# A change to a kernel

A Trainium2 kernel in Tile. Each change is traced through the code before it is run; then its result is given, and at the end why.

## The inputs

From the reference program:

~~~python
D_MODEL = 1024
BATCH = 1
SEQ = 256
DEPTH = 2
GRID_W = 64
CTX_LEN = 256
N_MOD = 9
RMS_EPS = 1e-6
GN_EPS = 1e-6
D_FF = 2816
NA_HEADS = 8
NA_HEAD_DIM = 64
NA_WIDTH = NA_HEADS * NA_HEAD_DIM
WIN_R = 8
WIN_C = 16
HY_WIDTH = D_MODEL - NA_WIDTH
HY_BANDS = 8
HY_EMB = 1 + 2 * HY_BANDS
HY_ORDER = 64
HY_TARGET = 1e-2
HY_FAST_PCT = 0.3
HY_SLOW_PCT = 1.5
EVEN_IN = 3 * NA_WIDTH + 3 * HY_WIDTH
EVEN_CAT = NA_WIDTH + HY_WIDTH
RET_HEADS = 4
RET_KEY_DIM = D_MODEL // RET_HEADS
RET_VAL_DIM = 2 * RET_KEY_DIM
RET_QK = RET_HEADS * RET_KEY_DIM
RET_V = RET_HEADS * RET_VAL_DIM
RET_IN = 2 * RET_QK + 2 * RET_V
RET_CHUNK = 128
ROPE_BASE = 10000.0
kernel_name = "hybrid_na_hyena_retention_dit"
~~~

The reference program's inputs, by name, type and shape:

~~~text
x: float32 [1, 256, 1024]
c: float32 [1, 1024]
ctx: float32 [1, 256, 1024]
c_ctx: float32 [1024]
w_mod: float32 [2, 1024, 9216]
b_mod: float32 [2, 9216]
norm_gain: float32 [2, 3, 1024]
ffn_a_in: float32 [2, 1024, 5632]
ffn_a_out: float32 [2, 2816, 1024]
ffn_b_in: float32 [2, 1024, 5632]
ffn_b_out: float32 [2, 2816, 1024]
even_in: float32 [1, 1024, 3072]
even_out: float32 [1, 1024, 1024]
na_q_gain: float32 [1, 64]
na_k_gain: float32 [1, 64]
na_rpb: float32 [1, 8, 15, 31]
hy_conv_w: float32 [1, 3, 1536]
hy_conv_b: float32 [1, 1536]
hy_fw1: float32 [1, 17, 64]
hy_fb1: float32 [1, 64]
hy_fw2: float32 [1, 64, 64]
hy_fb2: float32 [1, 64]
hy_fw3: float32 [1, 64, 64]
hy_fb3: float32 [1, 64]
hy_fw4: float32 [1, 64, 1024]
hy_freq: float32 [1, 64]
hy_bias: float32 [1, 512]
ret_in: float32 [1, 1024, 6144]
ret_out: float32 [1, 2048, 1024]
ret_logit_f: float32 [1, 4]
ret_logit_b: float32 [1, 4]
~~~

## The kernel

This version passes the check below. Parts that the changes do not touch are left out, as marked.

~~~python
import math
from contextlib import ExitStack
import numpy as np
import concourse.bass as bass
import concourse.tile as tile
from concourse import mybir
F32 = mybir.dt.float32
F32R = mybir.dt.float32r
BF16 = mybir.dt.bfloat16
AF = mybir.ActivationFunctionType
ALU = mybir.AluOpType
AX = mybir.AxisListType
P = 128
D = 1024
KB = D // P
L = 256
TOK = 2 * L
DFF = 2816
NJ = DFF // P
NH = NJ // 2
EPS = 1e-6
MAGIC = 12582912.0
LOG_SET = "natural_log_exp_and_others"
WSLOT = NH * P
C_GAIN = 0
C_BMOD = C_GAIN + 48
C_C2 = C_BMOD + 144
C_CONV = C_C2 + 16
C_QKG = C_CONV + 48
# ... lines 30 to 35 left out
C_ID = C_LOGIT + 8
C_ONE = C_ID + P
C_BLK = C_ONE + P
C_N = C_BLK + P
def _mod_order():
    return [(0, i) for i in range(2, 9)] + [(1, i) for i in range(9)]
# ... lines 42 to 56 stand in the diff
    def page(shape=None, dt=F32, name="page"):
        tag = free.pop(0)
        low[0] = min(low[0], len(free))
        t = pagep.tile(shape or [P, TOK], dt, tag=tag, name=name)
        held[id(t)] = (tag, t)
        return t
    def drop(*ts):
        for t in ts:
            free.append(held.pop(id(t))[0])
    def ps(shape=None, name="ps"):
        return psp.tile(shape or [P, 512], F32, tag="ps", name=name)
    def act(out, in_, func, **k):
        S.activation(out=out, in_=in_, func=func, **k)
    def f(ap):
        return ap.bitcast(F32)
    cst = one.tile([P, C_N], F32, name="cst")
    ident = cst[:, C_ID:C_ID + P]
    ones = cst[:, C_ONE:C_ONE + P]
    blk = cst[:, C_BLK:C_BLK + P]
    epst = one.tile([P, 1], F32, name="epst")
    scb = one.tile([P, 2, D], F32, name="scb")
    junk = one.tile([P, D], BF16, name="junk")
    MOD = [one.tile([P, 9, KB, 2], F32, name=f"mod{l}") for l in range(2)]
    gst = [one.tile([P, KB, 2], F32, name=f"gs{i}") for i in range(2)]
# ... lines 81 to 101 left out
    def w_dma():
        i = wpos["dma"]
        if i >= len(worder):
            return
        ap, n = worder[i]
        t = wraw.tile([P, WSLOT], F32, tag="raw", name="raw")
        SY.dma_start(out=t[:, :n], in_=ap)
        raws[i] = t
        wpos["dma"] += 1
    def w_split():
# ... lines 112 to 118 left out
        hi = whl.tile([P, WSLOT], F32R, tag="hi", name="whi")
        lo = whl.tile([P, WSLOT], F32R, tag="lo", name="wlo")
        act(hi[:, :n], t[:, :n], AF.Copy)
        V.tensor_tensor(out=lo[:, :n], in0=t[:, :n], in1=f(hi[:, :n]), op=ALU.subtract)
# ... lines 123 to 129 stand in the diff
        wpos["get"] += 1
        return hls.pop(i)
    def mm3(o, w, c0, c1, x, x0, x1, start, stop):
        T.matmul(o, lhsT=w[0][:, c0:c1], rhs=x[0][:, x0:x1], start=start, stop=False)
        T.matmul(o, lhsT=w[0][:, c0:c1], rhs=x[1][:, x0:x1], start=False, stop=False)
        T.matmul(o, lhsT=w[1][:, c0:c1], rhs=x[0][:, x0:x1], start=False, stop=stop)
# ... lines 136 to 142 left out
        t = modp.tile([P, D], F32, tag="wm", name="wm")
        SY.dma_start(out=t, in_=I["wmt"][n])
        mtile[n] = t
        mpos["dma"] += 1
    def mod_step(n=1):
        for _ in range(n):
# ... lines 149 to 153 left out
            l, idx, b = mlist[i]
            t = mtile.pop(i)
            bcol = cst[:, C_BMOD + l * 72 + idx * 8 + b:C_BMOD + l * 72 + idx * 8 + b + 1]
            for s in range(1 if (l == 1 and idx >= 5) else 2):
                V.tensor_tensor_reduce(out=junk, in0=t, in1=scb[:, s, :], scale=1.0, scalar=bcol,
                                       op0=ALU.mult, op1=ALU.add,
                                       accum_out=MOD[l][:, idx, b, s:s + 1])
            mpos["get"] += 1
            m_dma()
# ... lines 163 to 168 stand in the diff
    def xs(s, m):
# ... lines 170 to 195 stand in the diff
        drop(acc[s])
        return p
    def norm_chain(s, p):
# ... lines 199 to 215 stand in the diff
        V.scalar_tensor_tensor(out=gst[n % 2][:, :, :ns], in0=MOD[l][:, 3 * n + 1, :, :ns], scalar=1.0,
                               in1=gcol(l, n).unsqueeze(2).to_broadcast([P, KB, ns]),
                               op0=ALU.add, op1=ALU.mult)
# ... lines 219 to 221 left out
        V.tensor_scalar(out=gate[:, :, :ns], in0=MOD[l][:, 3 * n + 2, :, :ns], scalar1=1.0 if n == 1 else 0.5, scalar2=None,
                        op0=ALU.mult)
    H = []
    def h_alloc():
        H.clear()
        for k in range(KB):
            H.append((page(dt=F32R, name="hhi"), page(dt=F32R, name="hlo")))
    def h_free():
        for a in H:
            drop(*a)
        H.clear()
    def hdst(s, k):
        return H[k][0][:, s * L:(s + 1) * L], H[k][1][:, s * L:(s + 1) * L]
# ... lines 235 to 240 stand in the diff
        def stream(self, s):
            p = norm_mm(s)
# ... lines 243 to 251 stand in the diff
            for k in range(lo, hi):
                wt = w[k // per]
# ... lines 254 to 321 stand in the diff
            mm3(p[:, n0:n1], w, k * P, (k + 1) * P, H[k], n0, n1, k == 0, k == KB - 1)
        return p
    def split_to(src, hi, lo):
        act(hi, src, AF.Copy)
        V.tensor_tensor(out=lo, in0=src, in1=f(hi), op=ALU.subtract)
    def ffn(l, n, norm_in, norm_out, lat_only=False):
        w = L if lat_only else TOK
        for h in range(2):
            Gt = []
            def evac(pa, pb):
                sg = page([P, w], name="sg")
                act(sg, pa[:, :w], AF.Silu)
                V.tensor_tensor(out=sg, in0=sg, in1=pb[:, :w], op=ALU.mult)
                g = (page([P, w], F32R, "ghi"), page([P, w], F32R, "glo"))
                split_to(sg, g[0], g[1])
                drop(sg)
# ... lines 338 to 344 stand in the diff
            for j in range(j0, NH):
# ... lines 346 to 352 stand in the diff
                set_gate(l, n)
# ... lines 354 to 397 stand in the diff
            if i == 0:
                T.matmul(p[:64, :L], lhsT=cst[:17, C_FW1:C_FW1 + 64], rhs=cst[:17, C_EMB:C_EMB + L],
                         start=True, stop=True)
            else:
                c0 = C_FW2 if i == 1 else C_FW3
                T.matmul(p[:64, :L], lhsT=cst[:64, c0:c0 + 64], rhs=h, start=True, stop=True)
                drop(h)
            a = page([64, L], name="fa")
            n = page([64, L], name="fn")
            V.tensor_scalar(out=a, in0=p[:64, :L], scalar1=cst[:64, C_FB + 1 + i:C_FB + 2 + i], scalar2=freq,
# ... lines 408 to 419 stand in the diff
            pf = ps(name="pff"), ps(name="pfb")
            for j in range(2):
                T.matmul(pf[j], lhsT=h[:, i * P:(i + 1) * P], rhs=fw4[j], start=True, stop=True)
            hf = page(name="hf")
            hb = page(name="hb")
            V.tensor_tensor(out=hf, in0=pf[0], in1=win[i], op=ALU.mult)
            V.tensor_tensor(out=hb, in0=pf[1], in1=win[i], op=ALU.mult)
            V.tensor_tensor(out=hs[i], in0=hf, in1=hb, op=ALU.add)
            V.tensor_tensor(out=hd[i], in0=hb, in1=hf, op=ALU.subtract)
# ... lines 429 to 436 stand in the diff
                for tb in range(2):
# ... lines 438 to 457 stand in the diff
            pv = p.rearrange("p (s t) -> p s t", s=2)
            col = [cst[:, C_CONV + i * 12 + cb:C_CONV + i * 12 + cb + 1] for i in range(4)]
            act(u.rearrange("p s t -> p (s t)"), p, AF.Identity, scale=col[1], bias=col[3])
            V.scalar_tensor_tensor(out=u[:, :, 1:], in0=pv[:, :, :L - 1], scalar=col[0], in1=u[:, :, 1:],
                                   op0=ALU.mult, op1=ALU.add)
# ... lines 463 to 505 stand in the diff
            rsqrt(y, pss, 1.0 / 64, TOK)
# ... lines 507 to 579 stand in the diff
            q, k = qk[0][b], qk[1][b]
            bias = page([P, 2, 256], name="bias")
            SY.dma_start(out=bias, in_=I["rpb"][h])
# ... lines 583 to 613 left out
        def attend(h, prs, prc, po):
            r = slice(64 * (h % 2), 64 * (h % 2) + 64)
            pt = [page([P, 2, 256], name="pt") for _ in range(2)]
            for qb in range(2):
# ... lines 618 to 620 left out
                for i in range(2):
                    dst = pt[i][:, :, qb * P:(qb + 1) * P]
# ... lines 623 to 632 left out
            for kb in range(4):
                T.matmul(po[r, :L], lhsT=vt[kb][:, h * 64:(h + 1) * 64], rhs=pt[kb // 2][:, kb % 2, :],
                         start=kb == 0, stop=kb == 3)
            for kb in range(2):
# ... lines 637 to 661 stand in the diff
        xl = cst[:, C_LOGIT:C_LOGIT + 8]
        V.tensor_scalar(out=t8[0], in0=xl, scalar1=-1.0, scalar2=None, op0=ALU.mult)
        V.tensor_tensor(out=t8[0], in0=xl, in1=t8[0], op=ALU.max)
        act(t8[1], t8[0], AF.Exp, scale=-1.0)
        V.tensor_scalar(out=t8[0], in0=t8[1], scalar1=2.0, scalar2=None, op0=ALU.add)
        V.reciprocal(out=t8[0], in_=t8[0])
        V.tensor_tensor(out=t8[1], in0=t8[1], in1=t8[0], op=ALU.mult)
        V.tensor_tensor(out=t8[2], in0=t8[1], in1=t8[1], op=ALU.mult)
# ... lines 670 to 673 left out
        V.tensor_tensor(out=t8[0], in0=t8[0], in1=t8[1], op=ALU.mult)
        V.tensor_scalar(out=t8[3], in0=xl, scalar1=-1.0, scalar2=0.0, op0=ALU.mult, op1=ALU.max)
        V.scalar_tensor_tensor(out=t8[0], in0=t8[0], scalar=2.0, in1=t8[3], op0=ALU.mult, op1=ALU.add)
        V.tensor_scalar(out=lg, in0=t8[0], scalar1=-1.0, scalar2=None, op0=ALU.mult)
        lg256 = one.tile([P, 8], F32, name="lg256")
        V.tensor_scalar(out=lg256, in0=lg, scalar1=256.0, scalar2=None, op0=ALU.mult)
        nlg = t8[0]
        rope = page([P, 2, 256], name="rope")
        SY.dma_start(out=rope, in_=I["rope"])
# ... lines 683 to 715 left out
        def decay(h):
            lf, lb = lg[:, h:h + 1], lg[:, 4 + h:5 + h]
            dl, dc, t = page(name="dl"), page(name="dc"), page(name="dt")
# ... lines 719 to 728 left out
        V.tensor_scalar(out=nlg, in0=lg, scalar1=-1.0, scalar2=None, op0=ALU.mult)
        nlb = nlg[:, 4:8]
        def tok_proj(ntb, po, w, kh):
            for tb in range(ntb):
                for k4 in range(4):
                    k = kh * 4 + k4
                    hs_ = slice(tb * P, (tb + 1) * P)
                    ws_ = slice(k4 * 256, (k4 + 1) * 256)
                    T.matmul(po[tb], lhsT=H[k][0][:, hs_], rhs=w[0][:, ws_], start=k == 0, stop=False)
# ... lines 738 to 746 stand in the diff
                for kb in range(2):
                    tb = 2 * i + kb
# ... lines 749 to 751 left out
                dd = (dl, dc)[i]
                V.scalar_tensor_tensor(out=dd, in0=p.rearrange("p a b -> p (a b)"), scalar=1.0 / 16, in1=dd,
                                       op0=ALU.mult, op1=ALU.mult)
# ... lines 755 to 822 stand in the diff
    z = {}
    def featT(x):
        return x.T.reshape(4, 2, P, L).transpose(0, 2, 1, 3).reshape(4, P, 2 * L)
# ... lines 826 to 829 left out
    cst = np.zeros((P, C_N), f4)
# ... lines 831 to 835 left out
    cst[:, C_QKG] = np.tile(g["na_q_gain"][0], 2)
    cst[:, C_QKG + 1] = np.tile(g["na_k_gain"][0], 2)
# ... lines 838 to 849 left out
    cst[:, C_LOGIT + 4:C_LOGIT + 8] = g["ret_logit_b"][0]
    cst[:, C_ID:C_ID + P] = np.eye(P)
    cst[:, C_ONE:C_ONE + P] = 1.0
# ... lines 853 to 859 stand in the diff
        return w.reshape(K // P, P, C // P, P).transpose(2, 1, 0, 3).reshape(C // P, P, K)
    ffi, ffo = [], []
    for l in range(2):
        for nm in "ab":
# ... lines 864 to 869 left out
    def tok_tiles(w):
        C = w.shape[1]
# ... lines 872 to 881 stand in the diff
    wq, wk = wr[:, :1024][:, perm], wr[:, 1024:2048][:, perm]
    vt, gt = tok_tiles(wr[:, 2048:4096]), tok_tiles(wr[:, 4096:6144])
# ... lines 884 to 892 left out
    fwd = [np.cos(ph), np.sin(ph)]
    inv = [np.cos(ph).T / 256, -np.sin(ph).T / 256]
# ... lines 895 to 899 left out
    dc = c[None, :] - c[:, None] + 15
# ... lines 901 to 926 left out
~~~

## The check

Each version is built for the chip and then run in the instruction-level simulator with its race detector on. The run must end, and the outputs must be finite and agree with the reference within bounds. A version can fail by a data race, a semaphore race, a deadlock, NaN or inf, wrong values, a read of memory that it has not written, or a refusal by the build. The simulator fills memory that was never written with NaN and refuses most reads of bytes that still belong to an earlier tile. Tile gives a tile its slot at its first write; tiles of one tag take their slots in the order in which the code first writes them, while other ready work may be reordered; a deadlock over slots is found when the kernel is built.

## Change 1, to the kernel above

~~~diff
--- before.py
+++ after.py
@@ -42,15 +42,16 @@
 def body(ctx, tc, I, out):
     nc = tc.nc
     V, S, T, SY, G = nc.vector, nc.scalar, nc.tensor, nc.sync, nc.gpsimd
-    wraw = ctx.enter_context(tc.tile_pool(name="wraw", bufs=4))
+    wraw = ctx.enter_context(tc.tile_pool(name="wraw", bufs=3))
     whl = ctx.enter_context(tc.tile_pool(name="whl", bufs=4))
     modp = ctx.enter_context(tc.tile_pool(name="modp", bufs=2))
     one = ctx.enter_context(tc.tile_pool(name="one", bufs=1))
     pagep = ctx.enter_context(tc.tile_pool(name="pagep", bufs=1))
     sml = ctx.enter_context(tc.tile_pool(name="sml", bufs=6))
-    psp = ctx.enter_context(tc.tile_pool(name="psp", bufs=8, space=bass.MemoryType.PSUM))
+    psp = ctx.enter_context(tc.tile_pool(name="psp", bufs=7, space=bass.MemoryType.PSUM))
+    pso = ctx.enter_context(tc.tile_pool(name="pso", bufs=1, space=bass.MemoryType.PSUM))
     ctx.enter_context(tc.manual_schedule())
-    NPAGE = 57
+    NPAGE = 60
     free = [f"pg{i}" for i in range(NPAGE)]
     held = {}
     low = [NPAGE]
@@ -123,7 +124,7 @@
         hls[i] = (hi, lo)
         wpos["split"] += 1
         w_dma()
-    def w_get(ahead=2):
+    def w_get(ahead=3):
         i = wpos["get"]
         while wpos["split"] <= min(i + ahead, len(worder) - 1):
             w_split()
@@ -163,6 +164,12 @@
     def mod_need(l, idx):
         while mpos["get"] < len(mlist) and mlist[mpos["get"]][:2] <= (l, idx):
             mod_step()
+    def mark(n):
+        if "dbg" in I:
+            for s in range(2):
+                for m in range(4):
+                    if X[s][m] is not None:
+                        SY.dma_start(out=I["dbg"][n, s, m], in_=X[s][m])
     def gcol(l, n):
         return cst[:, C_GAIN + (l * 3 + n) * 8:C_GAIN + (l * 3 + n) * 8 + 8]
     X = [[None] * 4, [None] * 4]
@@ -170,26 +177,29 @@
         return X[s][m // 2][:, (m % 2) * L:(m % 2 + 1) * L]
     acc = [None, None]
     rr = [None, None]
-    def sumsq(s, m):
+    def sumsq(s, m, late=None):
         if m == 0:
             acc[s] = page([P, L], name="acc")
             act(acc[s], xs(s, 0), AF.Square)
             return
         t = page([P, L], name="sq")
         act(t, xs(s, m), AF.Square)
-        V.tensor_tensor(out=acc[s], in0=acc[s], in1=t, op=ALU.add)
-        drop(t)
+        def add():
+            V.tensor_tensor(out=acc[s], in0=acc[s], in1=t, op=ALU.add)
+            drop(t)
+        if late is None:
+            add()
+        else:
+            late.append(add)
     def rsqrt(y, src, scale, n):
         m = page([P, n], name="rs_m")
-        t = page([P, n], name="rs_t")
-        act(t, src, AF.Ln, scale=scale, bias=epst)
-        act(y, t, AF.Exp, scale=-0.5)
+        act(y, src, AF.Ln, scale=scale, bias=epst)
+        act(y, y, AF.Exp, scale=-0.5)
         V.tensor_scalar(out=m, in0=src, scalar1=scale, scalar2=EPS, op0=ALU.mult, op1=ALU.add)
-        act(t, y, AF.Square)
-        V.tensor_tensor(out=m, in0=m, in1=t, op=ALU.mult)
-        V.tensor_scalar(out=m, in0=m, scalar1=-0.5, scalar2=1.5, op0=ALU.mult, op1=ALU.add)
-        V.tensor_tensor(out=y, in0=y, in1=m, op=ALU.mult)
-        drop(m, t)
+        V.tensor_tensor(out=m, in0=m, in1=y, op=ALU.mult)
+        V.scalar_tensor_tensor(out=m, in0=m, scalar=-0.5, in1=y, op0=ALU.mult, op1=ALU.mult)
+        V.scalar_tensor_tensor(out=y, in0=m, scalar=1.5, in1=y, op0=ALU.add, op1=ALU.mult)
+        drop(m)
     def norm_mm(s):
         p = ps(name="ss")
         T.matmul(p[:, :L], lhsT=ones, rhs=acc[s], start=True, stop=True)
@@ -199,17 +209,15 @@
         rr[s] = page([P, L], name="rr")
         rsqrt(rr[s], p[:, :L], 1.0 / D, L)
     def norm_h(s, k, l, n, dst):
-        sc = gst[n % 2][:, k, s:s + 1]
         sh = MOD[l][:, 3 * n, k, s:s + 1]
         t = page([P, L], name="nh")
-        V.tensor_tensor(out=t, in0=xs(s, k), in1=rr[s], op=ALU.mult)
-        if k % 2:
-            act(t, t, AF.Identity, scale=sc, bias=sh)
-        else:
-            V.tensor_scalar(out=t, in0=t, scalar1=sc, scalar2=sh, op0=ALU.mult, op1=ALU.add)
-        act(dst[0], t, AF.Copy)
-        V.tensor_tensor(out=dst[1], in0=t, in1=f(dst[0]), op=ALU.subtract)
-        drop(t)
+        V.scalar_tensor_tensor(out=t, in0=xs(s, k), scalar=gst[n % 2][:, k, s:s + 1], in1=rr[s],
+                               op0=ALU.mult, op1=ALU.mult)
+        act(dst[0], t, AF.Identity, bias=sh)
+        def low():
+            V.scalar_tensor_tensor(out=dst[1], in0=t, scalar=sh, in1=f(dst[0]), op0=ALU.add, op1=ALU.subtract)
+            drop(t)
+        return low
     def set_gs(l, n):
         mod_need(l, 3 * n + 1)
         ns = 1 if (l, n) == (1, 2) else 2
@@ -235,6 +243,7 @@
     class Norm:
         def __init__(self, l, n, streams=(0, 1)):
             self.l, self.n, self.streams = l, n, streams
+            self.late = []
         def prep(self):
             S.preload_act_table_set(LOG_SET)
             set_gs(self.l, self.n)
@@ -243,9 +252,14 @@
             norm_chain(s, p)
         def blocks(self, s, ks):
             for k in ks:
-                norm_h(s, k, self.l, self.n, hdst(s, k))
+                self.late.append(norm_h(s, k, self.l, self.n, hdst(s, k)))
+                while len(self.late) > 1:
+                    self.late.pop(0)()
         def done(self, s):
             drop(rr[s])
+        def flush(self):
+            while self.late:
+                self.late.pop(0)()
     def out_gemm(acts, nk, tiles_per_m, l, n, lat_only, norm, first_late=0):
         per = nk // tiles_per_m
         def mm(p, c0, c1, w, x0, x1, lo=0, hi=nk):
@@ -254,68 +268,84 @@
                 kk = k % per
                 mm3(p[:, c0:c1], wt, kk * P, (kk + 1) * P, acts[k], x0, x1, k == 0, k == nk - 1)
         def evac(p, c0, s, m):
+            late = []
             V.scalar_tensor_tensor(out=xs(s, m), in0=p[:, c0:c0 + L], scalar=gate[:, m, s:s + 1],
                                    in1=xs(s, m), op0=ALU.mult, op1=ALU.add)
             if norm:
-                sumsq(s, m)
+                sumsq(s, m, late)
+            return late
+        def run(late):
+            for fn in late:
+                fn()
         last_full = KB - 2 if (norm and not lat_only) else KB
         for m in range(last_full):
             w = [w_get() for _ in range(tiles_per_m)]
             p = ps(name="po")
             mm(p, 0, L if lat_only else TOK, w, 0, L if lat_only else TOK)
-            evac(p, 0, 0, m)
+            late = evac(p, 0, 0, m)
             if not lat_only:
-                evac(p, L, 1, m)
+                late += evac(p, L, 1, m)
+            run(late)
             if m == 2 and norm:
                 norm.prep()
-            if m < 6:
+            if m < 4:
                 mod_step()
         if lat_only and norm:
             norm.stream(0)
             h_alloc()
             norm.blocks(0, range(KB))
             norm.done(0)
+            norm.flush()
             return
         if not norm:
             return
-        ws = [[w_get(0) for _ in range(tiles_per_m)] for _ in range(2)]
+        ws = [w_get(3), w_get(1)]
         pp = [ps(name="po") for _ in range(2)]
         for i in range(2):
-            mm(pp[i], 0, L, ws[i], 0, L)
-            evac(pp[i], 0, 0, 6 + i)
-        mm(pp[0], L, TOK, ws[0], L, TOK, 0, nk // 2 + 1)
+            mm(pp[i], 0, L, [ws[i]], 0, L)
+            run(evac(pp[i], 0, 0, 6 + i))
+        cut = nk // 2
+        mm(pp[0], L, TOK, [ws[0]], L, TOK, 0, cut)
         norm.stream(0)
-        mm(pp[0], L, TOK, ws[0], L, TOK, nk // 2 + 1, nk)
-        mm(pp[1], L, TOK, ws[1], L, TOK)
+        mm(pp[0], L, TOK, [ws[0]], L, TOK, cut, nk)
+        mm(pp[1], L, TOK, [ws[1]], L, TOK)
         free_acts()
         h_alloc()
-        norm.blocks(0, (0, 1))
-        evac(pp[0], L, 1, 6)
-        evac(pp[1], L, 1, 7)
-        norm.blocks(0, range(2, KB))
-        norm.done(0)
+        norm.blocks(0, (0,))
+        late = evac(pp[0], L, 1, 6)
+        norm.blocks(0, (1, 2))
+        run(late)
+        late = evac(pp[1], L, 1, 7)
+        norm.blocks(0, (3,))
+        run(late)
     pend_free = []
     def free_acts():
         for a in pend_free:
             drop(*a)
         pend_free.clear()
     def first_group(norm):
-        w = [w_get(0) for _ in range(4)]
+        w = [w_get(0), w_get(0)]
         p = [ps(name="fg") for _ in range(4)]
-        for half in range(2):
-            for k in range(KB):
-                for t in (0, 1) if half == 0 else (2, 3):
-                    mm3(p[t][:, :L], w[t], k * P, (k + 1) * P, H[k], 0, L, k == 0, k == KB - 1)
-                if half == 0 and k == 2:
-                    norm.stream(1)
-                    norm.blocks(1, range(KB))
-                    norm.done(1)
+        for k in range(KB):
+            for t in range(2):
+                mm3(p[t][:, :L], w[t], k * P, (k + 1) * P, H[k], 0, L, k == 0, k == KB - 1)
+            if k == 1:
+                norm.stream(1)
+                norm.blocks(0, range(4, KB))
+                norm.done(0)
+                w += [w_get(0), w_get(0)]
+                norm.blocks(1, range(KB))
+                norm.done(1)
+                norm.flush()
+        for k in range(KB):
+            for t in (2, 3):
+                mm3(p[t][:, :L], w[t], k * P, (k + 1) * P, H[k], 0, L, k == 0, k == KB - 1)
         for half in range(2):
             for k in range(KB):
                 for t in (0, 1) if half == 0 else (2, 3):
                     mm3(p[t][:, L:], w[t], k * P, (k + 1) * P, H[k], L, TOK, k == 0, k == KB - 1)
         return p
-    def in_tile(n0=0, n1=TOK, ahead=2):
+    def in_tile(n0=0, n1=TOK, ahead=3):
         w = w_get(ahead)
         p = ps(name="pi")
         for k in range(KB):
@@ -338,7 +368,7 @@
                 Gt.append(g)
             j0 = 0
             if h == 0 and not lat_only:
-                p = first_group(norm_in)
+                p = norm_in() if callable(norm_in) else first_group(norm_in)
                 evac(p[0], p[1])
                 evac(p[2], p[3])
                 j0 = 2
@@ -346,7 +376,7 @@
                 pa = in_tile(0, w)
                 pb = in_tile(0, w)
                 evac(pa, pb)
-                mod_step()
+                mod_step(2 if (l, n) == (0, 0) else 1)
             if h == 1:
                 h_free()
             if h == 0:
@@ -354,44 +384,13 @@
             pend_free.extend(Gt)
             out_gemm(Gt, NH, 1, l, n, lat_only, norm_out if h == 1 else None)
             free_acts()
-    SY.dma_start(out=cst, in_=I["cst"])
-    for s in range(2):
-        for m in range(4):
-            X[s][m] = page(name=f"x{s}{m}")
-            SY.dma_start(out=X[s][m], in_=I["xt"][s, m])
-    V.memset(epst, EPS)
-    V.tensor_scalar(out=cst[:, C_QKG:C_QKG + 1], in0=cst[:, C_QKG:C_QKG + 1], scalar1=0.125, scalar2=None,
-                    op0=ALU.mult)
-    c2 = cst[:, C_C2:C_C2 + 16]
-    act(c2, c2, AF.Silu)
-    pm = [ps(name="pm") for _ in range(2)]
-    for fb in range(KB):
-        for idx in range(2):
-            t = wraw.tile([P, WSLOT], F32, tag="raw", name="wm0")
-            SY.dma_start(out=t[:, :D], in_=I["wm0"][fb, idx])
-            for k in range(KB):
-                T.matmul(pm[idx][:, 2 * fb:2 * fb + 2], lhsT=t[:, k * P:(k + 1) * P],
-                         rhs=c2[:, 2 * k:2 * k + 2], start=k == 0, stop=k == KB - 1)
-    SY.dma_start(out=scb, in_=I["cbc"])
-    act(scb.rearrange("p a b -> p (a b)"), scb.rearrange("p a b -> p (a b)"), AF.Silu)
-    for idx in range(2):
-        b0 = C_BMOD + idx * 8
-        V.tensor_tensor(out=MOD[0][:, idx], in0=pm[idx][:, :16].rearrange("p (k s) -> p k s", s=2),
-                        in1=cst[:, b0:b0 + 8].unsqueeze(2).to_broadcast([P, KB, 2]), op=ALU.add)
+    FILT = {}
     def hyena_filter():
-        fw4 = page([64, TOK], name="fw4a"), page([64, TOK], name="fw4b")
-        win = [page(name="win") for _ in range(2)]
-        dft = page([P, 2, 256], name="dftc"), page([P, 2, 256], name="dfts")
-        drow = page([1, TOK], name="drow")
-        for i in range(2):
-            SY.dma_start(out=fw4[i], in_=I["fw4"][:, i * TOK:(i + 1) * TOK])
-            SY.dma_start(out=win[i], in_=I["win"][i])
-            SY.dma_start(out=dft[i], in_=I["dft"][i])
-        SY.dma_start(out=drow, in_=I["hyd"])
+        fw4, win, dft, drow = FILT["in"]
         freq = cst[0:64, C_FB:C_FB + 1]
         c1 = 6.28125
-        c2_ = 0.00193500518798828125
-        c3 = 2 * math.pi - c1 - c2_
+        c2 = 0.00193500518798828125
+        c3 = 2 * math.pi - c1 - c2
         h = None
         for i in range(3):
             p = ps(name="pf")
@@ -408,12 +407,13 @@
                             op0=ALU.add, op1=ALU.mult)
             V.tensor_scalar(out=n, in0=a, scalar1=1.0 / (2 * math.pi), scalar2=MAGIC, op0=ALU.mult, op1=ALU.add)
             V.tensor_scalar(out=n, in0=n, scalar1=-MAGIC, scalar2=None, op0=ALU.add)
-            for c in (c1, c2_, c3):
+            for c in (c1, c2, c3):
                 V.scalar_tensor_tensor(out=a, in0=n, scalar=-c, in1=a, op0=ALU.mult, op1=ALU.add)
             V.tensor_scalar(out=a, in0=a, scalar1=math.pi, scalar2=-math.pi, op0=ALU.min, op1=ALU.max)
             h = page([64, L], name="fh")
             act(h, a, AF.Sin)
             drop(a, n)
+            yield
         hs = [page(name="hsum") for _ in range(2)]
         hd = [page(name="hdif") for _ in range(2)]
         for i in range(2):
@@ -429,8 +429,8 @@
             if i == 0:
                 V.tensor_tensor(out=hs[i][0:1, :], in0=hs[i][0:1, :], in1=drow, op=ALU.add)
             drop(hf, hb)
+            yield
         drop(h, drow, *fw4, *win)
-        spec = {}
         for nm, src, tab in (("r", hs, dft[0]), ("i", hd, dft[1])):
             for mb in range(2):
                 p = ps(name="pspec")
@@ -438,20 +438,97 @@
                     T.matmul(p, lhsT=tab[:, tb, mb * P:(mb + 1) * P], rhs=src[tb], start=tb == 0, stop=tb == 1)
                 o = page(name="spec")
                 act(o, p, AF.Copy)
-                spec[nm, mb] = o
-        drop(*hs, *hd, *dft)
-        return spec
-    spec = hyena_filter()
-    n0 = Norm(0, 0)
-    for s in range(2):
-        for m in range(KB):
-            sumsq(s, m)
-    n0.prep()
-    h_alloc()
-    n0.stream(0)
-    n0.blocks(0, range(KB))
-    n0.done(0)
-    ffn(0, 0, n0, Norm(0, 1))
+                FILT[nm, mb] = o
+                yield
+            drop(*src, tab)
+    def start():
+        SY.dma_start(out=cst, in_=I["cst"])
+        for m in range(4):
+            X[0][m] = page(name=f"x0{m}")
+            SY.dma_start(out=X[0][m], in_=I["xt"][0, m])
+        fw4 = page([64, TOK], name="fw4a"), page([64, TOK], name="fw4b")
+        win = [page(name="win") for _ in range(2)]
+        dft = page([P, 2, 256], name="dftc"), page([P, 2, 256], name="dfts")
+        drow = page([1, TOK], name="drow")
+        FILT["in"] = fw4, win, dft, drow
+        for i in range(2):
+            SY.dma_start(out=fw4[i], in_=I["fw4"][:, i * TOK:(i + 1) * TOK])
+            SY.dma_start(out=win[i], in_=I["win"][i])
+        SY.dma_start(out=drow, in_=I["hyd"])
+        for m in range(4):
+            X[1][m] = page(name=f"x1{m}")
+            SY.dma_start(out=X[1][m], in_=I["xt"][1, m])
+        for i in range(2):
+            SY.dma_start(out=dft[i], in_=I["dft"][i])
+        V.memset(epst, EPS)
+        V.tensor_scalar(out=cst[:, C_QKG:C_QKG + 1], in0=cst[:, C_QKG:C_QKG + 1], scalar1=0.125, scalar2=None,
+                        op0=ALU.mult)
+        c2 = cst[:, C_C2:C_C2 + 16]
+        act(c2, c2, AF.Silu)
+        for _ in range(3):
+            w_dma()
+        wm = []
+        def wm_dma():
+            n = len(wm)
+            if n < 4 * KB:
+                t = page(name="wm0")
+                SY.dma_start(out=t, in_=I["wm0"][n // 4, n % 4])
+                wm.append(t)
+        fl = hyena_filter()
+        next(fl)
+        for m in range(0, 4):
+            sumsq(0, m)
+        next(fl)
+        for m in range(4, KB):
+            sumsq(0, m)
+        next(fl)
+        S.preload_act_table_set(LOG_SET)
+        h_alloc()
+        while len(free) > 8:
+            wm_dma()
+        p0 = norm_mm(0)
+        for m in range(0, KB):
+            sumsq(1, m)
+        next(fl)
+        norm_chain(0, p0)
+        next(fl)
+        p1 = norm_mm(1)
+        norm_chain(1, p1)
+        w = [w_get(0) for _ in range(4)]
+        pg = [ps(name="fg") for _ in range(4)]
+        pm = pso.tile([P, KB, 2, 2], F32, tag="po", name="pmod")
+        for fb in range(KB + 1):
+            if fb < KB:
+                for i in range(4):
+                    t = wm[4 * fb + i]
+                    idx, kh = divmod(i, 2)
+                    for k4 in range(4):
+                        k = kh * 4 + k4
+                        T.matmul(pm[:, fb, idx, :], lhsT=t[:, k4 * P:(k4 + 1) * P],
+                                 rhs=c2[:, 2 * k:2 * k + 2], start=k == 0, stop=k == KB - 1)
+                for i in range(4):
+                    drop(wm[4 * fb + i])
+                    wm_dma()
+                b0 = C_BMOD + fb
+                V.tensor_tensor(out=MOD[0][:, 0:2, fb, :], in0=pm[:, fb],
+                                in1=cst[:, b0:b0 + 9:8].unsqueeze(2).to_broadcast([P, 2, 2]), op=ALU.add)
+                V.tensor_scalar(out=gst[0][:, fb, :], in0=MOD[0][:, 1, fb, :], scalar1=1.0,
+                                scalar2=cst[:, C_GAIN + fb:C_GAIN + fb + 1], op0=ALU.add, op1=ALU.mult)
+                for fn in [norm_h(s, fb, 0, 0, hdst(s, fb)) for s in range(2)]:
+                    fn()
+            if fb:
+                k = fb - 1
+                for t in range(4):
+                    mm3(pg[t], w[t], k * P, (k + 1) * P, H[k], 0, TOK, k == 0, k == KB - 1)
+            next(fl, None)
+        for _ in fl:
+            pass
+        drop(*rr)
+        SY.dma_start(out=scb, in_=I["cbc"])
+        act(scb.rearrange("p a b -> p (a b)"), scb.rearrange("p a b -> p (a b)"), AF.Silu)
+        return pg
+    ffn(0, 0, start, Norm(0, 1))
+    mark(0)
     def mixer0(norm_in, norm_out):
         def conv(p, cb, name):
             u = page([P, 2, L], name=name)
@@ -463,43 +540,17 @@
             V.scalar_tensor_tensor(out=u[:, :, :L - 1], in0=pv[:, :, 1:], scalar=col[2], in1=u[:, :, :L - 1],
                                    op0=ALU.mult, op1=ALU.add)
             return u
-        zT = [page(name="zT") for _ in range(4)]
-        def z_block(j, p1, pv):
-            a = conv(p1, 4 + j, "x1c")
-            b = conv(pv, 8 + j, "vc")
-            V.tensor_tensor(out=a, in0=a, in1=b, op=ALU.mult)
-            drop(b)
-            return a
-        def z_trans(j, z):
-            p = ps([P, 4, P], name="pzt")
-            zz = z.rearrange("p s t -> p (s t)")
-            for tb in range(4):
-                T.transpose(p[:, tb, :], zz[:, tb * P:(tb + 1) * P], ident)
-            drop(z)
-            for tb in range(4):
-                act(zT[tb][:, j * P:(j + 1) * P], p[:, tb, :], AF.Copy)
-        p = first_group(norm_in)
-        z = [z_block(0, p[0], p[1]), z_block(1, p[2], p[3])]
-        for j in (2, 3):
-            p1 = in_tile()
-            pv = in_tile()
-            z_trans(j - 2, z[j - 2])
-            z.append(z_block(j, p1, pv))
+        qk = [[], []]
+        vt = []
         x0c = []
-        for j in range(4):
-            p = in_tile()
-            if j < 2:
-                z_trans(2 + j, z[2 + j])
-            x0c.append(conv(p, j, "x0c"))
-        dft = [page([P, 2, 256], name="dft") for _ in range(4)]
-        for i in range(4):
-            SY.dma_start(out=dft[i], in_=I["dft"][i])
-        S.preload_act_table_set(LOG_SET)
-        qk = [[], []]
-        def qk_block(w, p):
+        zT = []
+        z = {}
+        def qk_sq(p):
             sq = page(name="qsq")
             act(sq, p, AF.Square)
-            pss = ps(name="qss")
+            return sq
+        def qk_norm(w, p, sq):
+            pss = pso.tile([P, 512], F32, tag="po", name="qss")
             T.matmul(pss, lhsT=blk, rhs=sq, start=True, stop=True)
             drop(sq)
             y = page(name="qy")
@@ -507,73 +558,26 @@
             V.scalar_tensor_tensor(out=y, in0=p, scalar=cst[:, C_QKG + w:C_QKG + w + 1], in1=y,
                                    op0=ALU.mult, op1=ALU.mult)
             qk[w].append(y)
-        prev = None
-        for w in range(2):
-            for b in range(4):
-                p = in_tile()
-                if prev:
-                    qk_block(*prev)
-                prev = (w, p)
-        vt = [page(name="vt") for _ in range(4)]
-        pv = [ps(name="pv") for _ in range(4)]
-        for c in range(2):
-            for kh in range(2):
-                w = w_get()
-                for tb in range(4):
-                    o = pv[tb][:, c * 256:(c + 1) * 256]
-                    for k4 in range(4):
-                        k = kh * 4 + k4
-                        hs_ = slice(tb * P, (tb + 1) * P)
-                        ws_ = slice(k4 * 256, (k4 + 1) * 256)
-                        T.matmul(o, lhsT=H[k][0][:, hs_], rhs=w[0][:, ws_], start=k == 0, stop=False)
-                        T.matmul(o, lhsT=H[k][0][:, hs_], rhs=w[1][:, ws_], start=False, stop=False)
-                        T.matmul(o, lhsT=H[k][1][:, hs_], rhs=w[0][:, ws_], start=False, stop=k == KB - 1)
-                if prev:
-                    qk_block(*prev)
-                    prev = None
-        for tb in range(4):
-            act(vt[tb], pv[tb], AF.Copy)
-        h_free()
+        def z_block(j, p1, pv):
+            a = conv(p1, 4 + j, "x1c")
+            b = conv(pv, 8 + j, "vc")
+            V.tensor_tensor(out=a, in0=a, in1=b, op=ALU.mult)
+            drop(b)
+            z[j] = a
+        def z_trans(j):
+            if not zT:
+                zT.extend(page(name="zT") for _ in range(4))
+            p = ps([P, 4, P], name="pzt")
+            zz = z[j].rearrange("p s t -> p (s t)")
+            for tb in range(4):
+                T.transpose(p[:, tb, :], zz[:, tb * P:(tb + 1) * P], ident)
+            drop(z.pop(j))
+            for tb in range(4):
+                act(zT[tb][:, j * P:(j + 1) * P], p[:, tb, :], AF.Copy)
         cat = {}
         def cat_put(i, src):
             cat[i] = (page(dt=F32R, name="chi"), page(dt=F32R, name="clo"))
             split_to(src, *cat[i])
-        Y = {}
-        for s in range(2):
-            for mb in range(2):
-                pz = [ps(name="pz") for _ in range(2)]
-                for i in range(2):
-                    for tb in range(2):
-                        T.matmul(pz[i], lhsT=dft[i][:, tb, mb * P:(mb + 1) * P], rhs=zT[2 * s + tb],
-                                 start=tb == 0, stop=tb == 1)
-                hr, hi = spec["r", mb], spec["i", mb]
-                yr, yi, t = page(name="yr"), page(name="yi"), page(name="yt")
-                V.tensor_tensor(out=yr, in0=pz[0], in1=hr, op=ALU.mult)
-                V.tensor_tensor(out=t, in0=pz[1], in1=hi, op=ALU.mult)
-                V.tensor_tensor(out=yr, in0=yr, in1=t, op=ALU.add)
-                V.tensor_tensor(out=yi, in0=pz[0], in1=hi, op=ALU.mult)
-                V.tensor_tensor(out=t, in0=pz[1], in1=hr, op=ALU.mult)
-                V.tensor_tensor(out=yi, in0=yi, in1=t, op=ALU.subtract)
-                drop(t)
-                Y[s, mb] = (yr, yi)
-        drop(*zT)
-        drop(*spec.values())
-        for cb in range(4):
-            p = ps(name="py")
-            for s in range(2):
-                n = 0
-                for i in range(2):
-                    for mb in range(2):
-                        T.matmul(p[:, s * L:(s + 1) * L], lhsT=Y[s, mb][i][:, cb * P:(cb + 1) * P],
-                                 rhs=dft[2 + i][:, mb, :], start=n == 0, stop=n == 3)
-                        n += 1
-            t = x0c[cb].rearrange("p s t -> p (s t)")
-            V.tensor_tensor(out=t, in0=t, in1=p, op=ALU.mult)
-            cat_put(4 + cb, t)
-            drop(x0c[cb])
-        for y in Y.values():
-            drop(*y)
-        drop(*dft)
         def scores(h):
             b = h // 2
             r = slice(64 * (h % 2), 64 * (h % 2) + 64)
@@ -637,25 +641,128 @@
                 T.matmul(po[r, L:], lhsT=vt[2 + kb][:, h * 64:(h + 1) * 64], rhs=ptc[:, kb, :],
                          start=kb == 0, stop=kb == 1)
             drop(*pt, ptc, prc, *prs)
-        cur = scores(0)
-        po = None
-        for h in range(8):
-            nxt = scores(h + 1) if h < 7 else None
+        scored = {}
+        po = {}
+        def sc(h):
+            scored[h] = scores(h)
+        def at(h):
             if h % 2 == 0:
-                po = ps(name="pao")
-            attend(h, *cur, po)
+                po[0] = pso.tile([P, 512], F32, tag="po", name="pao")
+            attend(h, *scored.pop(h), po[0])
             if h % 2:
-                cat_put(h // 2, po)
-            cur = nxt
-        drop(*vt, *qk[0], *qk[1])
+                cat_put(h // 2, po[0])
+                drop(qk[0][h // 2], qk[1][h // 2])
+        p = first_group(norm_in)
+        todo = [(i % 2, p[i]) for i in range(4)]
+        sqs = [qk_sq(todo[0][1])]
+        def qk_step():
+            if todo:
+                w, pp = todo.pop(0)
+                sq = sqs.pop(0)
+                if todo:
+                    sqs.append(qk_sq(todo[0][1]))
+                qk_norm(w, pp, sq)
+        for i in range(4):
+            todo.append((i % 2, in_tile()))
+            qk_step()
+            if i % 2:
+                qk_step()
+        pv = [ps(name="pv") for _ in range(4)]
+        for c in range(2):
+            for kh in range(2):
+                w = w_get()
+                for tb in range(4):
+                    o = pv[tb][:, c * 256:(c + 1) * 256]
+                    for k4 in range(4):
+                        k = kh * 4 + k4
+                        hs_ = slice(tb * P, (tb + 1) * P)
+                        ws_ = slice(k4 * 256, (k4 + 1) * 256)
+                        T.matmul(o, lhsT=H[k][0][:, hs_], rhs=w[0][:, ws_], start=k == 0, stop=False)
+                        T.matmul(o, lhsT=H[k][0][:, hs_], rhs=w[1][:, ws_], start=False, stop=False)
+                        T.matmul(o, lhsT=H[k][1][:, hs_], rhs=w[0][:, ws_], start=False, stop=k == KB - 1)
+                if c == 0:
+                    qk_step()
+        for tb in range(4):
+            vt.append(page(name="vt"))
+            act(vt[tb], pv[tb], AF.Copy)
+        pc = {}
+        plan = {0: [(sc, 0)], 1: [(z_block, 0)], 2: [(at, 0), (z_trans, 0)], 3: [(z_block, 1), (sc, 1)],
+                4: [(at, 1), (z_trans, 1)], 5: [(z_block, 2), (sc, 2)], 6: [(at, 2), (z_trans, 2)],
+                7: [(z_block, 3), (sc, 3)], 8: [(at, 3), (z_trans, 3)], 9: [(sc, 4)], 10: [(at, 4)], 11: [(sc, 5)]}
+        for i in range(12):
+            pc[i] = in_tile()
+            if i >= 8:
+                x0c.append(conv(pc.pop(i), i - 8, "x0c"))
+            for fn, j in plan[i]:
+                if fn is z_block:
+                    z_block(j, pc.pop(2 * j), pc.pop(2 * j + 1))
+                else:
+                    fn(j)
+        h_free()
+        dft = [page([P, 2, 256], name="dft") for _ in range(4)]
+        for i in range(4):
+            SY.dma_start(out=dft[i], in_=I["dft"][i])
+        Y = {}
+        def fwd(s, mb):
+            pz = [ps(name="pz") for _ in range(2)]
+            for i in range(2):
+                for tb in range(2):
+                    T.matmul(pz[i], lhsT=dft[i][:, tb, mb * P:(mb + 1) * P], rhs=zT[2 * s + tb],
+                             start=tb == 0, stop=tb == 1)
+            hr, hi = FILT["r", mb], FILT["i", mb]
+            yr, yi, t = page(name="yr"), page(name="yi"), page(name="yt")
+            V.tensor_tensor(out=yr, in0=pz[0], in1=hr, op=ALU.mult)
+            V.tensor_tensor(out=t, in0=pz[1], in1=hi, op=ALU.mult)
+            V.tensor_tensor(out=yr, in0=yr, in1=t, op=ALU.add)
+            V.tensor_tensor(out=yi, in0=pz[0], in1=hi, op=ALU.mult)
+            V.tensor_tensor(out=t, in0=pz[1], in1=hr, op=ALU.mult)
+            V.tensor_tensor(out=yi, in0=yi, in1=t, op=ALU.subtract)
+            drop(t)
+            Y[s, mb] = (yr, yi)
+        def inv(cb):
+            p = ps(name="py")
+            for s in range(2):
+                n = 0
+                for i in range(2):
+                    for mb in range(2):
+                        T.matmul(p[:, s * L:(s + 1) * L], lhsT=Y[s, mb][i][:, cb * P:(cb + 1) * P],
+                                 rhs=dft[2 + i][:, mb, :], start=n == 0, stop=n == 3)
+                        n += 1
+            t = x0c[cb].rearrange("p s t -> p (s t)")
+            V.tensor_tensor(out=t, in0=t, in1=p, op=ALU.mult)
+            cat_put(4 + cb, t)
+            drop(x0c[cb])
+        at(5)
+        sc(6)
+        fwd(0, 0)
+        fwd(0, 1)
+        sc(7)
+        at(6)
+        fwd(1, 0)
+        fwd(1, 1)
+        at(7)
+        drop(*zT, *vt)
+        for cb in range(4):
+            inv(cb)
+        for y in Y.values():
+            drop(*y)
+        drop(*dft)
+        drop(*[FILT[a, b] for a in "ri" for b in range(2)])
+        if "dbg" in I:
+            for i in range(8):
+                for x in range(2):
+                    SY.dma_start(out=I["dbgc"][i, x], in_=f(cat[i][x]))
         set_gate(0, 1)
         pend_free.extend(cat.values())
-        out_gemm([cat[i] for i in (4, 5, 6, 7, 0, 1, 2, 3)], KB, 1, 0, 1, False, norm_out)
+        out_gemm([cat[i] for i in range(KB)], KB, 1, 0, 1, False, norm_out)
     n2 = Norm(0, 2)
     n1 = Norm(0, 1)
     mixer0(n1, n2)
+    mark(2)
     ffn(0, 2, n2, Norm(1, 0))
+    mark(3)
     ffn(1, 0, Norm(1, 0), Norm(1, 1))
+    mark(4)
     def mixer1(norm_in, norm_out):
         lg = one.tile([P, 8], F32, name="lg")
         t8 = [one.tile([P, 8], F32, name=f"t8{i}") for i in range(4)]
@@ -738,9 +845,9 @@
                     T.matmul(po[tb], lhsT=H[k][0][:, hs_], rhs=w[1][:, ws_], start=False, stop=False)
                     T.matmul(po[tb], lhsT=H[k][1][:, hs_], rhs=w[0][:, ws_], start=False, stop=k == KB - 1)
         ro = []
-        D_ = decay(0)
-        for h in range(4):
-            dl, dc = D_
+        hd = {"D": decay(0)}
+        def scores(h):
+            dl, dc = hd["D"]
             pt = [(page([P, 2, L], F32R, "phi"), page([P, 2, L], F32R, "plo")) for _ in range(2)]
             for i in range(2):
                 p = ps([P, 2, L], name="pst")
@@ -755,68 +862,94 @@
                 split_to(dd, pt[i][0].rearrange("p a b -> p (a b)"), pt[i][1].rearrange("p a b -> p (a b)"))
             drop(dl, dc, *kT[h], qT[h])
             if h < 3:
-                D_ = decay(h + 1)
+                hd["D"] = decay(h + 1)
             else:
                 drop(*dist)
-            vh = [(page(dt=F32R, name="vhi"), page(dt=F32R, name="vlo")) for _ in range(4)]
-            pv = [ps(name="pv") for _ in range(4)]
-            for c in range(2):
-                for kh in range(2):
-                    tok_proj(4, [q[:, c * 256:(c + 1) * 256] for q in pv], w_get(), kh)
-            for tb in range(4):
-                split_to(pv[tb], *vh[tb])
-            pg = [ps(name="pg") for _ in range(2)]
-            for c in range(2):
-                for kh in range(2):
-                    tok_proj(2, [q[:, c * 256:(c + 1) * 256] for q in pg], w_get(), kh)
-            sg = [page(name="sgate") for _ in range(2)]
-            for qb in range(2):
-                act(sg[qb], pg[qb], AF.Silu)
+            return pt
+        def tiles(ntb, po, n):
+            c, kh = divmod(n, 2)
+            tok_proj(ntb, [q[:, c * 256:(c + 1) * 256] for q in po], w_get(), kh)
+            mod_step()
+        def pv_norm(h, qb, pt, vh):
+            p = ps(name="po")
+            for kb in range(4):
+                a = [pt[kb // 2][x][:, kb % 2, qb * P:(qb + 1) * P] for x in range(2)]
+                T.matmul(p, lhsT=a[0], rhs=vh[kb][0], start=kb == 0, stop=False)
+                T.matmul(p, lhsT=a[0], rhs=vh[kb][1], start=False, stop=False)
+                T.matmul(p, lhsT=a[1], rhs=vh[kb][0], start=False, stop=kb == 3)
+            st = sml.tile([P, 6], F32, tag="bn", name="bn")
+            mv = sml.tile([P, 2], F32, tag="mv", name="mv")
+            y = sml.tile([P, 4], F32, tag="gy", name="gy")
+            V.bn_stats(out=st, in_=p)
+            V.bn_aggr(out=mv, in_=st)
+            act(y[:, 1:2], mv[:, 1:2], AF.Ln, bias=epst)
+            act(y[:, 0:1], y[:, 1:2], AF.Exp, scale=-0.5)
+            V.tensor_scalar(out=y[:, 1:2], in0=mv[:, 1:2], scalar1=EPS, scalar2=y[:, 0:1],
+                            op0=ALU.add, op1=ALU.mult)
+            V.tensor_tensor(out=y[:, 1:2], in0=y[:, 1:2], in1=y[:, 0:1], op=ALU.mult)
+            V.tensor_scalar(out=y[:, 1:2], in0=y[:, 1:2], scalar1=-0.5, scalar2=1.5, op0=ALU.mult, op1=ALU.add)
+            V.tensor_tensor(out=y[:, 0:1], in0=y[:, 0:1], in1=y[:, 1:2], op=ALU.mult)
+            o = page(name="on")
+            V.tensor_scalar(out=o, in0=p, scalar1=mv[:, 0:1], scalar2=y[:, 0:1], op0=ALU.subtract, op1=ALU.mult)
+            return o
+        def gate_mul(o, pgq):
+            sg = page(name="sgate")
+            act(sg, pgq, AF.Silu)
+            V.tensor_tensor(out=o, in0=o, in1=sg, op=ALU.mult)
+            drop(sg)
+        def o_trans(h, os):
             rot = [(page([P, 2, L], F32R, "rohi"), page([P, 2, L], F32R, "rolo")) for _ in range(2)]
             for qb in range(2):
-                p = ps(name="po")
-                for kb in range(4):
-                    a = [pt[kb // 2][x][:, kb % 2, qb * P:(qb + 1) * P] for x in range(2)]
-                    T.matmul(p, lhsT=a[0], rhs=vh[kb][0], start=kb == 0, stop=False)
-                    T.matmul(p, lhsT=a[0], rhs=vh[kb][1], start=False, stop=False)
-                    T.matmul(p, lhsT=a[1], rhs=vh[kb][0], start=False, stop=kb == 3)
-                st = sml.tile([P, 6], F32, tag="bn", name="bn")
-                mv = sml.tile([P, 2], F32, tag="mv", name="mv")
-                y = sml.tile([P, 4], F32, tag="gy", name="gy")
-                V.bn_stats(out=st, in_=p)
-                V.bn_aggr(out=mv, in_=st)
-                act(y[:, 0:1], mv[:, 1:2], AF.Sqrt, bias=epst)
-                V.reciprocal(out=y[:, 0:1], in_=y[:, 0:1])
-                V.tensor_scalar(out=y[:, 1:2], in0=mv[:, 1:2], scalar1=EPS, scalar2=y[:, 0:1],
-                                op0=ALU.add, op1=ALU.mult)
-                V.tensor_tensor(out=y[:, 1:2], in0=y[:, 1:2], in1=y[:, 0:1], op=ALU.mult)
-                V.tensor_scalar(out=y[:, 1:2], in0=y[:, 1:2], scalar1=-0.5, scalar2=1.5, op0=ALU.mult, op1=ALU.add)
-                V.tensor_tensor(out=y[:, 0:1], in0=y[:, 0:1], in1=y[:, 1:2], op=ALU.mult)
-                o = page(name="on")
-                V.tensor_scalar(out=o, in0=p, scalar1=mv[:, 0:1], scalar2=y[:, 0:1], op0=ALU.subtract, op1=ALU.mult)
-                V.tensor_tensor(out=o, in0=o, in1=sg[qb], op=ALU.mult)
                 pt2 = ps([P, 4, P], name="pot")
                 for j in range(4):
-                    T.transpose(pt2[:, j, :], o[:, j * P:(j + 1) * P], ident)
-                drop(o)
+                    T.transpose(pt2[:, j, :], os[qb][:, j * P:(j + 1) * P], ident)
+                drop(os[qb])
                 for i in range(2):
                     split_to(pt2[:, 2 * i:2 * i + 2, :], rot[i][0][:, :, qb * P:(qb + 1) * P],
                              rot[i][1][:, :, qb * P:(qb + 1) * P])
+            ro.extend(rot)
+        prev = None
+        pt = scores(0)
+        for h in range(4):
+            pv = [ps(name="pv") for _ in range(4)]
+            for n in range(4):
+                tiles(4, pv, n)
+                if n == 0 and prev:
+                    o_trans(h - 1, prev)
+            vh = []
+            for tb in range(4):
+                vh.append((page(dt=F32R, name="vhi"), page(dt=F32R, name="vlo")))
+                split_to(pv[tb], *vh[tb])
+            pg = [ps(name="pg") for _ in range(2)]
+            tiles(2, pg, 0)
+            if h < 3:
+                npt = scores(h + 1)
+            tiles(2, pg, 1)
+            os = [pv_norm(h, qb, pt, vh) for qb in range(2)]
+            tiles(2, pg, 2)
+            tiles(2, pg, 3)
             for a in vh + pt:
                 drop(*a)
-            drop(*sg)
-            ro += rot
+            for qb in range(2):
+                gate_mul(os[qb], pg[qb])
+            S.preload_act_table_set(LOG_SET)
+            prev = os
+            pt = npt
+        hd["last"] = prev
         h_free()
         set_gate(1, 1)
+        o_trans(3, hd["last"])
         acts = [(r[0][:, j, :], r[1][:, j, :]) for r in ro for j in range(2)]
         pend_free.extend(ro)
         out_gemm(acts, 16, 2, 1, 1, True, norm_out)
     mixer1(Norm(1, 1), Norm(1, 2, (0,)))
     X[1] = [None] * 4
+    mark(5)
     free_acts()
     ffn(1, 2, None, None, lat_only=True)
     for m in range(4):
         SY.dma_start(out=out[m], in_=X[0][m])
+    print("pages left at the tightest:", low[0])
 def _layout(inp):
     g = {k: np.asarray(v) for k, v in inp.items()}
     f4 = np.float32
@@ -853,7 +986,8 @@
     cst[:, C_BLK:C_BLK + P] = np.kron(np.eye(2), np.ones((64, 64)))
     z["cst"] = cst
     wm = g["w_mod"]
-    z["wm0"] = wm[0, :, :2 * D].reshape(KB, P, 2, KB, P).transpose(3, 2, 1, 0, 4).reshape(KB, 2, P, D)
+    z["wm0"] = wm[0, :, :2 * D].reshape(KB, P, 2, KB, P).transpose(3, 2, 1, 0, 4).reshape(KB, 2, P, 2, 512).transpose(
+        0, 1, 3, 2, 4).reshape(KB, 4, P, 512)
     z["wmt"] = np.concatenate([wm[l, :, i * D:(i + 1) * D].T.reshape(KB, P, D) for l, i in _mod_order()])
     def feat_tiles(w, n):
         K, C = w.shape
@@ -872,10 +1006,10 @@
         return w.reshape(2, 4, P, C // 256, 256).transpose(3, 0, 2, 1, 4).reshape(C // 256 * 2, P, D)
     we = g["even_in"][0]
     fe = feat_tiles(we, 0)
-    order = [16, 20, 17, 21, 18, 22, 19, 23, 12, 13, 14, 15, 0, 1, 2, 3, 4, 5, 6, 7]
+    order = [0, 4, 1, 5, 2, 6, 3, 7]
+    hyo = [16, 20, 17, 21, 18, 22, 19, 23, 12, 13, 14, 15]
     eo = g["even_out"][0]
-    eo = np.concatenate([eo[512:], eo[:512]])
-    z["ev"] = np.concatenate([fe[order], tok_tiles(we[:, 1024:1536]), feat_tiles(eo, 0)])
+    z["ev"] = np.concatenate([fe[order], tok_tiles(we[:, 1024:1536]), fe[hyo], feat_tiles(eo, 0)])
     wr = g["ret_in"][0]
     perm = np.concatenate([h * 256 + np.concatenate([np.arange(64), 128 + np.arange(64), 64 + np.arange(64),
                                                      192 + np.arange(64)]) for h in range(4)])
~~~

### Trace

1. Hunks in order.
 - Pools: `wraw` 4→3; `psp` 8→7 plus `pso` 1; `NPAGE` 57→60.
 - `w_get` default `ahead` 2→3, against four `whl` slots per tag.
 - `mark`: DMAs only if "dbg" is in `I`.
 - `sumsq` gets `late`; `rsqrt` uses one page less; `norm_h` returns a closure `low` that writes `dst[1]`.
 - `Norm` gains `self.late`, a `blocks` that keeps one closure back, and `flush`.
 - `out_gemm`: `late` lists, `ws = [w_get(3), w_get(1)]`, stream 0 blocks 0 to 3 only.
 - `first_group`: two weights, then two more; blocks 4 to 7 of stream 0, then stream 1, then `flush`.
 - `ffn`: callable `norm_in`, `mod_step(2)`.
 - `hyena_filter` becomes a generator; `start` interleaves modulation, filter and first GEMM.
 - `mixer0`: reordered attention, qk and hyena; `qss`, `pao` and `pmod` share tag "po" in `pso`.
 - `mixer1`: closures, Ln/Exp in place of Sqrt.
 - Layout: `wm0` in quarters, `ev` reordered.

2. Space. One raw slot is 1408*4 = 5632 B; three pages add 6144 B. Growth is 512 B per partition. `wraw` 16896, `whl` 45056, `modp` 8192, pages 122880, `scb` 8192, `junk` 2048 and `MOD` 1152 give 204416 B. The width of `cst` depends on omitted constants, so the full total cannot be formed; growth is small. PSUM is 7+1 = 8 banks, and the Trainium skill's PSUM page gives 8 banks of 2 KiB per partition, so it fits.

3. `rsqrt`. y = exp(-0.5 ln(v)); m = scale*src+EPS, then m*y, then m*(-0.5)*y, then (m+1.5)*y. That is the same Newton step. `m` is dropped after its last read. This closes on `scalar=1.5, in1=y, op0=ALU.add, op1=ALU.mult`.

4. `wm0`. The layout axes become (fb, idx, kh, p, 512), reshaped to 4 quarters. The DMA reads `[n // 4, n % 4]`, and `idx, kh = divmod(i, 2)` matches. The groups in `pm` are opened one after another: i=0,1 finish idx 0 before i=2,3 open idx 1. A later `first_mm` clears bits and not data, so finished sums stay readable.

5. Pages in `start`. Held: 8 X, 2 fw4, 2 win, 2 dft, 1 drow = 15; `h_alloc` adds 16; `h` and `acc[0]` make 33, leaving 27. `while len(free) > 8` takes 19 for `wm0`. Then `norm_mm(0)` frees one (9), `acc[1]` takes one (8), hs and hd take four (4), hf and hb go down to 2 and back to 4. `rr[0]` makes 3; the next filter pass dips to 1. `norm_mm(1)` frees one and `rr[1]` takes it: 3. fb=0 uses two for `norm_h`, down to 1, and the next generator step drops six. No underflow here.

6. Bias and gain in `start`. `cst[:, b0:b0 + 9:8]` picks columns fb and fb+8, the idx 0 and idx 1 biases. `gst[0][:, fb, :]` and `MOD[0][:, 0:2, fb, :]` are written just before `norm_h(s, fb, 0, 0, ...)` reads them. Both closures run at once through `fn()`. The GEMM with k = fb-1 follows. At fb=8 only k=7 runs. Closed for `start`.

7. `mixer0` order. `order` gives q0,k0,q1,k1..., matching `i % 2`. Consumption is 4+4 feature tiles, 4 token tiles, 12 hyena tiles, 8 output tiles, which is the layout of `ev`. qk queue: 4 entries, then 5→4, 5→3, 4→3, 4→2, and the two c==0 steps empty it. Two waiting plus four `pv` is six of seven PSUM slots. In `pso`, each `pao` is evacuated by `cat_put` before the next even head. `drop(qk[0][h // 2], ...)` at h=1 comes after `sc(1)`, and at h=7 after `sc(7)`. Closed.

8. Weights: can five hi/lo tiles be live? `ws`: `w_get(3)` splits i..i+3 and `w_get(1)` adds none. `first_group` then takes i+2 and i+3, and later i+4 and i+5 after i and i+1 are consumed. In `mixer1`, `out_gemm(acts, 16, 2, ...)` calls `w_get()` twice before any matmul: the second asks for i+4, whose slot is that of i, and i is read only later in program order. ACT and DVE would wait for the PE; the matmuls on i and i+1 need only earlier splits and earlier evacuations. With the PE's matmuls on its own queue not held behind that split, no cycle follows. Part of `w_split` is unseen, so this is possible, not certain.

9. Deferred low halves. `blocks` does `self.late.append(norm_h(...))` then `while len(self.late) > 1: self.late.pop(0)()`. One closure always stays in that `Norm` object. Question: who runs the one left at the end of `out_gemm`?
 Full-width path, by hand:
 - `norm.blocks(0, (0,))`: late = [low0].
 - `norm.blocks(0, (1, 2))`: runs low0, low1; late = [low2].
 - `norm.blocks(0, (3,))`: runs low2; late = [low3].
 `run(late)` after it runs the local list of sumsq adds, not `self.late`. The path ends with no `flush`; only the `lat_only` branch has `norm.flush()`.

10. The consumer. `first_group(norm)` uses its own argument: `norm.blocks(0, range(4, KB))` would pop low3 if the object were the same. For `ffn(0, 0, start, Norm(0, 1))` the output norm is an anonymous object. `mixer0(n1, n2)` receives `n1 = Norm(0, 1)`, a new object with `self.late = []`. Its `blocks` and `flush` run only its own closures: stream 0 blocks 4 to 7 and stream 1 blocks 0 to 7. The anonymous object's low3 is never called. `rr`, `acc` and `H` are shared across objects, but `late` is per instance.

11. The bytes. `hdst(0, 3)` gives `H[3][1][:, 0:256]`. `h_alloc` took a fresh page tile for it; no other line writes that half. `blocks(1, ...)` writes only `[:, 256:512]`, so the tile does get a first write and a slot before k=3. In `first_group`, k=0 and k=1 read completed blocks; at k=3 `mm3(p[t][:, :L], w[t], ..., H[k], 0, L, ...)` issues `rhs=x[1][:, x0:x1]` with `x[1] = H[3][1]`, columns 0 to 255. Those bytes are unwritten in this tile, holding either an earlier tile's data or NaN. The read is unconditional.

12. Correction to the reach of step 9: mixer0's output norm `n2` is the same object that `ffn(0, 2, n2, ...)` takes, so that hand-over closes. `ffn(0, 2, n2, Norm(1, 0))` followed by `ffn(1, 0, Norm(1, 0), Norm(1, 1))` repeats the fault, as does the hand-over into `mixer1(Norm(1, 1), ...)` if its omitted lines call `first_group`. Each lost closure also keeps its page `t` held.

13. Weighing. The unwritten low half of block 3, stream 0, is certain on every schedule and is first read at the start of mixer0. The fifth weight slot in mixer1 is only a possible build-time deadlock, and the leaked pages a possible exhaustion. Wrong values would follow only if the read were allowed. The forecast is a refused read of memory that this tile never wrote.

Verdict before the run: it reads memory that it has not written, or goes out of bounds (chance of passing: 3 in 100).

### Result

The version read memory that it had not written, or went out of bounds.

~~~text
RuntimeError: Attempt to read data for sbuf tensor hlo_3092 (id: 462) accessed memory that's potentially conflicting with
  - hlo_206 (line 61, 
~~~

## Trying a fix

Steps 9 to 11 found it. hlo_3092 (id 462) fits the unwritten low page; hlo_206, created at line 61, is the earlier owner; the message is cut after that. A flush ending the full-width path covers every hand-over, whichever Norm object comes next.

~~~diff
--- before.py
+++ after.py
@@ -319,4 +319,5 @@
         norm.blocks(0, (3,))
         run(late)
+        norm.flush()
     pend_free = []
     def free_acts():
~~~

The flush writes the low half of block 3 after the last sum of squares and before any following group reads it, and it frees the closure's page, so page demand only falls. A shared object such as n2 simply continues with an empty list. The remaining risk is a hidden second fault, such as the fifth weight slot in mixer1, although the message came from a run after a finished build, which speaks against a slot deadlock. Chance of passing: 85 in 100.

The patched version passed the check.

The run confirms that the lost closure was the fault and that no second fault stops the check; the patched version was not run on a chip. This is a cure: the low half of block 3 is written before its first read. At the one hand-over through `n2`, from `mixer0` to `ffn(0, 2, n2, ...)`, the object was already shared, and there the flush gives up the deferral of that half past the return of `out_gemm`. One object per hand-over would mend the calls themselves.

## Why change 1 failed

The deciding rule, that most reads of bytes that still belong to an earlier tile are refused, comes from the check; which object owns the closure comes from the code. Before the change `norm_h` wrote `dst[1]` at once, so no later call was needed to complete a block. A chip would be harmed (not run): by the code the matmul takes stale bytes as the low part.

The trace in hindsight. The forecast before the first run was right. Steps 9 to 11 decided it: one closure always retained, no flush on the full-width path, and a different `Norm` object at the consumer. Step 2 could not total the space because constants for `cst` are left out, and step 8 rested partly on unseen lines of `w_split`. The patched version keeps the same weight requests and meets no deadlock, which settles step 8's doubt for this check. The page loss of step 12, one `t` page per lost closure over up to three hand-overs, follows from the code; the flush removes it. The message bears out the earlier-tile half of step 11's "an earlier tile's data or NaN".

To carry over. When an immediate write becomes a closure queued on an object, check that the last closure is run before the first read: either the producer drains the queue, or the next stage drains the same object. Two objects built with equal arguments do not share the queue.
